# A change to a kernel

A Trainium2 kernel in Tile. Each change is traced through the code before it is run; then its result is given, and at the end why.

## The inputs

From the reference program:

~~~python
D_MODEL = 1024
BATCH = 1
SEQ = 256
DEPTH = 2
DEC_BATCH = 1
DEC_SEQ = 1024
PAST_LEN = 512
GRID_W = 64
HEAD_DIM = 64
N_Q_HEADS = 8
N_KV_HEADS = 2
Q_PER_KV = N_Q_HEADS // N_KV_HEADS
ATTN_W = N_Q_HEADS * HEAD_DIM
KV_W = N_KV_HEADS * HEAD_DIM
Q_BLOCK = 128
ROPE_THETA = 10000.0
ATTN_SCALE = HEAD_DIM ** -0.5
HY_W = 512
HY_SHORT = 3
HY_BANDS = 16
HY_EMB = 2 * HY_BANDS + 1
HY_FH = 64
HY_DECAY_MIN = math.log(100.0) / 1.5
HY_DECAY_MAX = math.log(100.0) / 0.3
LRU_W = 512
LRU_BLOCKS = 8
LRU_BS = LRU_W // LRU_BLOCKS
LRU_CONV = 4
LRU_C = 8.0
D_MIX = ATTN_W + HY_W + LRU_W
PROJ_SIZES = (ATTN_W, KV_W, KV_W, ATTN_W, HY_W, HY_W, HY_W, HY_W, LRU_W, LRU_W)
D_PROJ = sum(PROJ_SIZES)
PROJ_SPLITS = tuple(int(s) for s in np.cumsum(PROJ_SIZES)[:-1])
EPS = 1e-6
F32 = jnp.float32
kernel_name = 'hymba_flow_hybrid_step'
~~~

The reference program's inputs, by name, type and shape:

~~~text
x_prompt: float32 [1, 256, 1024]
x_sample: float32 [1, 1024, 1024]
cache_k: float32 [1, 2, 512, 2, 64]
cache_v: float32 [1, 2, 512, 2, 64]
state_lru: float32 [1, 2, 2, 512]
c: float32 [1, 1024]
c_ctx: float32 [1024]
norm_g: float32 [2, 1024]
w_ada: float32 [2, 1024, 3072]
b_ada: float32 [2, 3072]
w_in: float32 [2, 1024, 4352]
q_norm_g: float32 [2, 64]
k_norm_g: float32 [2, 64]
hy_short_w: float32 [2, 3, 1536]
hy_short_b: float32 [2, 1536]
hy_filt_w1: float32 [2, 33, 64]
hy_filt_b1: float32 [2, 64]
hy_filt_w2: float32 [2, 64, 64]
hy_filt_b2: float32 [2, 64]
hy_filt_w3: float32 [2, 64, 1024]
hy_filt_freq: float32 [2, 2, 64]
hy_filt_decay: float32 [2, 1024]
hy_bias: float32 [2, 512]
lru_conv_w: float32 [2, 4, 512]
lru_conv_b: float32 [2, 512]
lru_wa: float32 [2, 2, 8, 64, 64]
lru_ba: float32 [2, 2, 512]
lru_wx: float32 [2, 2, 8, 64, 64]
lru_bx: float32 [2, 2, 512]
lru_lambda: float32 [2, 2, 512]
w_out: float32 [2, 1536, 1024]
final_g: float32 [1024]
~~~

## The kernel

This version passes the check below. Parts that the changes do not touch are left out, as marked.

~~~python
import math
from contextlib import ExitStack
import numpy as np
import concourse.bass as bass
import concourse.tile as tile
from concourse import mybir
from concourse._compat import with_exitstack
F32 = mybir.dt.float32
F16 = mybir.dt.float16
AF = mybir.ActivationFunctionType
ALU = mybir.AluOpType
AX = mybir.AxisListType
ADD, SUB, MUL, MAX, MIN = ALU.add, ALU.subtract, ALU.mult, ALU.max, ALU.min
P = 128
DEPTH = 2
D = 1024
NL = 1024
NP = 256
T = NL + NP
PAST = 512
NK = PAST + NL + NP
GAP = 1026
W5 = 1288
CH = ((0, 512), (512, 512), (1024, 256))
KT = 8
NMIX = 12
# ... lines 27 to 35 left out
C45 = math.cos(math.pi / 4)
K1 = math.cos(math.pi / 8)
K3 = math.cos(3 * math.pi / 8)
TILES = (["k", "v"] + [f"q{h}{g}" for g in range(2) for h in "ab"] + [f"ga{i}" for i in range(4)]
         + [f"hy{n}{i}" for n in "0123" for i in range(4)] + [f"lx{i}" for i in range(4)]
# ... lines 41 to 46 stand in the diff
               ("hb", 4), ("lw", 16), ("lb", 4), ("ba", 8), ("bx", 8), ("lam", 8), ("h0", 8), ("final", 8)):
    _prm(_n, _c)
NPRM = sum(v[1] for v in PRM.values())
@with_exitstack
def hybrid_step(ctx, tc, xT, cT, w_ada, w_in, w_out, prm, fpk, w1, w2, w3, decay, ck, cv, wlru,
                feats, negt, rope, sgn, ones_h, hbias, bones, ident_in, fwl, fwp, ivl, ivp,
                yT, newk, newv, newh):
    nc = tc.nc
    cp = ctx.enter_context(tc.tile_pool(name="cp", bufs=1))
    sp = ctx.enter_context(tc.tile_pool(name="sp", bufs=1))
    wp = ctx.enter_context(tc.tile_pool(name="wp", bufs=2))
    sm = ctx.enter_context(tc.tile_pool(name="sm", bufs=2))
    ps = ctx.enter_context(tc.tile_pool(name="ps", bufs=2, space=bass.MemoryType.PSUM))
    dr = ctx.enter_context(tc.tile_pool(name="dr", bufs=1, space=bass.MemoryType.DRAM))
    V, A, G, PE = nc.vector, nc.scalar, nc.gpsimd, nc.tensor
    uid = [0]
# ... lines 63 to 69 stand in the diff
        return S("y", (P, 4, 256))
    def B(tag, shape=(P, 512), dt=F32):
        return S(tag, shape, dt)
    def PS(tag, shape=(P, 512)):
        return ps.tile(list(shape), F32, tag=tag, name=nm(tag), bufs=BUFS[tag])
    def load(dst, src):
        return nc.sync.dma_start(dst, src)
    def stt(out, a, s, b, o0=MUL, o1=ADD, eng=None):
        (eng or V).scalar_tensor_tensor(out, a, s, b, o0, o1)
    def tt(out, a, b, op, eng=None):
# ... lines 80 to 85 stand in the diff
        return t
    ident = const("ident", [P, P], ident_in)
    ones = const("ones", [P, P], ones_h)
    bo = const("bo", [P, 2, P], bones)
    pr = const("pr", [P, DEPTH, NPRM], prm)
    fp = const("fp", [P, 4], fpk)
    ngt = const("ngt", [P, 20], negt)
    cT_t = const("cT", [P, KT, 2], cT)
# ... lines 94 to 101 stand in the diff
    modv = cp.tile([P, DEPTH, 24, 2], F32, name="modv")
    sh_t = cp.tile([P, DEPTH, 8, 2], F32, name="sh_t")
    sc_t = cp.tile([P, DEPTH, 8, 2], F32, name="sc_t")
    gt_t = cp.tile([P, DEPTH, 8, 2], F32, name="gt_t")
    fin_t = cp.tile([P, 8], F32, name="fin_t")
    hba = cp.tile([P, DEPTH, 16], F32, name="hba")
    Hl = dr.tile([DEPTH, 2, 8, P, 2, 256], F32, name="Hl")
    Hp = dr.tile([DEPTH, 2, 2, P, 2, 256], F32, name="Hp")
    Xs = dr.tile([KT, P, T], F32, name="Xs")
    Qd = dr.tile([2, 2, 2, P, T], F16, name="Qd")
    Md = dr.tile([8, P, 2, T], F16, name="Md")
    k1 = [cp.tile([P, NK], F16, name=f"k1{g}") for g in range(2)]
    k2 = [cp.tile([P, NK], F16, name=f"k2{g}") for g in range(2)]
    va = [cp.tile([P, NK // P, 2, 65], F16, name=f"va{g}") for g in range(2)]
# ... lines 116 to 119 left out
    def pv(l, name, i=0):
        o, n = PRM[name]
        return pr[:, l, o + i:o + i + 1]
# ... lines 123 to 125 left out
    def small_params():
        V.tensor_scalar(fin_t, pvs(0, "final"), -0.5, None, MUL)
        for l in range(DEPTH):
            o = PRM["qga"][0]
            V.tensor_scalar(pr[:, l, o:o + 3], pr[:, l, o:o + 3], -0.5, None, MUL)
            V.tensor_scalar(hba[:, l, :], pr[:, l, PRM["ba"][0]:PRM["ba"][0] + 16], 0.5, None, MUL)
            e = sm.tile([P, 8], F32, name=nm("e"), tag="e0")
            y = sm.tile([P, 8], F32, name=nm("y"), tag="e1")
            y2 = sm.tile([P, 8], F32, name=nm("y2"), tag="e2")
            z = sm.tile([P, 8], F32, name=nm("z"), tag="e3")
# ... lines 136 to 146 left out
            tt(z, z, y, MUL)
            V.tensor_scalar(y, lam, -1.0, 0.0, MUL, MAX)
            stt(z, z, 2.0, y)
# ... lines 150 to 155 stand in the diff
            load(ft[:33, :512], feats[:, cs])
            rhs = ft[:33, :512]
            hd = B("by")
            for st, wt in ((0, w1_t), (1, w2_t)):
                p = PS("m")
                PE.matmul(p, wt, rhs, start=True, stop=True)
                y = B("by")
                k = B("by")
                y0, k0 = y[:, :512], k[:, :512]
                fr = fp[:, 2 + st:3 + st]
                V.tensor_scalar(y0, p, fp[:, st:st + 1], fr, ADD, MUL)
# ... lines 167 to 171 left out
                dst = hd if st else k0
                act(dst, y0, AF.Sin)
                rhs = dst
            load(Hd[:, cs], hd)
    def butterfly16(u, v, pre):
        mk = lambda s: Y()
        (u0, u1), (v0, v1) = u, v
# ... lines 179 to 182 left out
        stt(w[:, 0], a[:, 1], C45, v0[:, 0])
        stt(w[:, 1], a[:, 1], -C45, v0[:, 0])
# ... lines 185 to 192 left out
        stt(x[:, 0], b[:, 1], C45, v1[:, 0])
        stt(x[:, 1], b[:, 1], C45, v1[:, 0], MUL, SUB)
        stt(x[:, 2], b[:, 0], K3 / K1, b[:, 2])
        stt(x[:, 3], b[:, 2], -K3 / K1, b[:, 0])
        stt(go0[:, 1], x[:, 2], K1, x[:, 0])
        stt(go0[:, 3], x[:, 2], K1, x[:, 0], MUL, SUB)
# ... lines 199 to 224 stand in the diff
        x = PS("m", (P, 2, 256))
        for o in range(2):
            PE.matmul(x[:, o], cn[:, m[2 * o]], g[0], start=True, stop=False)
            PE.matmul(x[:, o], cn[:, m[2 * o + 1]], g[1], start=False, stop=True)
        return x
    def filter_spectra(l):
        rows = slice(64 * l, 64 * l + 64)
        for hf in range(2):
            w3_t = B("by", (P, 2, 256))
            load(w3_t[rows], w3[rows].rearrange("p (w c) -> p w c", w=2)[:, :, 256 * hf:256 * hf + 256])
            dec = B("by", (P, 2, 256))
            load(dec, bass.AP(tensor=decay.tensor, offset=decay.offset + l * 1024 + 256 * hf,
                              ap=[[0, P], [512, 2], [1, 256]]))
            for kind in (1, 0):
                nb = (16, 4)[kind]
                base = (0, 2048)[kind]
# ... lines 241 to 247 stand in the diff
                        bw = int(j >= nb // 2)
                        if j4 % 2 == 0:
                            p = PS("m", (P, 2, 256))
                        PE.matmul(p[:, j4 % 2], hd[rows, P * j4:P * j4 + P], w3_t[rows, bw], start=True, stop=True)
# ... lines 252 to 257 stand in the diff
                        V.memset(F[0][0:1, 2], 0.0)
                    act(E, F[b4], AF.Abs)
                    if b4 == 0:
# ... lines 261 to 275 stand in the diff
                if kind == 0:
                    u = [Y(), Y()]
# ... lines 278 to 284 stand in the diff
                    tt(u[:, 2:4], F[0][:, 0:2], F[0][:, 2:4], SUB)
                    w = Y()
                    tt(w[:, 0], u[:, 0], u[:, 1], ADD)
                    tt(w[:, 1], u[:, 0], u[:, 1], SUB)
                    gs = {0: (w[:, 0], w[:, 1]), 1: (u[:, 2], u[:, 3])}
                for q, g in gs.items():
                    x = spectrum(g, q, (fwl, fwp)[kind])
# ... lines 292 to 297 stand in the diff
            ada.sc = sc
            th = sm.tile([P, KT, 2], F32, name="th_c")
            act(th, cT_t, AF.Tanh, scale=0.5)
            V.tensor_scalar(th, th, 0.5, 0.5, MUL, ADD)
            tt(sc, th, cT_t, MUL)
        W = 1024 if l == 0 else 512
        for c in range(3072 // W):
            if l == 0:
                p = [PS("s"), PS("s")]
            else:
                p = [PS("acc")]
            for k in range(KT):
                wt = Y().rearrange("p a b -> p (a b)") if l == 0 else B("bn")
                load(wt[:, :W], w_ada[l, k, :, W * c:W * c + W])
                for i, pi in enumerate(p):
                    PE.matmul(pi[:2], sc[:, k], wt[:, 512 * i:512 * i + 512], start=(k == 0), stop=(k == KT - 1))
            for i, pi in enumerate(p):
                row = B("ba" if l == 0 else "bn")
                V.tensor_copy(row[:2, :512], pi[:2])
                pt = PS("o" if l == 0 else "acc")
                for j in range(4):
                    PE.transpose(pt[:, 2 * j:2 * j + 2], row[:2, P * j:P * j + P], ident[:2, :2])
                o = W // P * c + 4 * i
                b = pr[:, l, PRM["b_ada"][0] + o:PRM["b_ada"][0] + o + 4]
                tt(modv[:, l, o:o + 4], pt[:, :8].rearrange("p (a b) -> p a b", b=2),
                   b[:, :, None].to_broadcast([P, 4, 2]), ADD)
            if (c + 1) * W == 2048:
                ada_in(l)
            yield
        V.tensor_scalar(gt_t[:, l], modv[:, l, 16:24], 1.0 / SW, None, MUL)
# ... lines 328 to 332 left out
    def rstd_m2(out, ss, n):
        f = ss.shape[-1]
        y = B("bn")[:, :f]
        t = B("bn")[:, :f]
# ... lines 337 to 339 left out
        tt(y, y, t, MUL)
        tt(y, y, t, MUL)
# ... lines 342 to 350 stand in the diff
                act(d, x, AF.Square)
            else:
                sq = B("bn")[:, :n]
                act(sq, x, AF.Square)
                tt(d, d, sq, ADD, eng)
        def rstd(self, c0, n):
            p = PS("m")
            PE.matmul(p[:, :n], ones, self.at(c0, n), start=True, stop=True)
            r = B("bn")
            rstd_m2(r[:, :n], p[:, :n], D)
            return r[:, :n]
    def make_h(l, xs, sq):
        h = [S("h", (P, 2, W5), F16) for _ in range(KT)]
        def scale(c0, n):
            r = sq.rstd(c0, n)
            for i in range(KT):
                x = xs[i][:, c0:c0 + n]
                tt(x, x, r, MUL)
        if l == 0:
            make_h.ada = ada(0)
            next(make_h.ada)
            for c0, n in CH:
                scale(c0, n)
            filter_hidden()
            next(make_h.ada)
        for c0, n in CH:
            if l:
                scale(c0, n)
            s = 0 if c0 < NL else 1
            for i in range(KT):
                x = xs[i][:, c0:c0 + n]
                hi, lo = h[i][:, 0, c0:c0 + n], h[i][:, 1, c0:c0 + n]
                act(hi, x, AF.Identity, scale=sc_t[:, l, i, s:s + 1], bias=sh_t[:, l, i, s:s + 1])
# ... lines 384 to 394 stand in the diff
        return hi, lo
    def inproj(*a):
        for _ in inproj_steps(*a):
            pass
    def proj(w, h, c0, n):
# ... lines 400 to 410 stand in the diff
            evac(c0, n, proj(w, h, c0, n))
            yield
    def raw_chunk(t, acc, n):
        act(t[:, :n], acc, AF.Copy, scale=ISU)
# ... lines 415 to 417 left out
    def padded(dst):
        G.memset(dst[:, 0:1], 0.0)
        G.memset(dst[:, 1025:1027], 0.0)
        G.memset(dst[:, 1283:1285], 0.0)
        return lambda c0, n, a: act(dst[:, c0 + 1 + 2 * (c0 >= NL):c0 + 1 + 2 * (c0 >= NL) + n], a, AF.Copy, scale=ISU)
    def gated(dst):
        def f(c0, n, a):
            d = dst[:, c0:c0 + n]
            act(d, a, AF.Tanh, scale=0.5 * ISU)
            stt(d, d, 1.0, a, ADD, MUL)
        return f
    GS = 0.5 * ISU
    def conv(u, taps, bias):
        t = S("a")
        for a, b, o in ((0, NL, 0), (NL, T, GAP - NL)):
            act(t[:, a:b], u[:, a + o:b + o], AF.Identity, scale=taps[0], bias=bias)
            for j in range(1, len(taps)):
                stt(t[:, a:b], u[:, a + o + j:b + o + j], taps[j], t[:, a:b])
        return t
    def mix_split(m):
        mx = S("a", (P, 2, W5), F16)
        act(mx[:, 0, :T], m[:, :T], AF.Copy)
        tt(mx[:, 1, :T], m[:, :T], mx[:, 0, :T], SUB, G)
        return mx
    def park(i, m):
        for c0, n in CH:
            t = B("ba", (P, 2, 512), F16)
# ... lines 445 to 458 stand in the diff
            for c0, n in CH:
                for z, dst, bo_ in ((0, ta, 4 * d + i), (1, ti, 8 + 4 * d + i)):
# ... lines 461 to 478 stand in the diff
            L, Q = slice(0, NL), slice(NL, T)
            if d:
                L, Q = slice(NL - 1, None, -1), slice(T - 1, NL - 1, -1)
            V.tensor_tensor_scan(ta[:, L], a[:, L], ti[:, L], h0, MUL, ADD)
            V.tensor_tensor_scan(ta[:, Q], a[:, Q], ti[:, Q], 0.0, MUL, ADD)
# ... lines 484 to 512 stand in the diff
                p = PS("m", (P, 2, 256))
            for i in range(2):
# ... lines 515 to 520 stand in the diff
            nq = (8, 2)[kind]
            if kind:
                pos_k = {0: 0, 1: 1}
            else:
# ... lines 525 to 530 stand in the diff
                tt(w[:, 1], zt[2][:, 0], zt[2][:, 1], SUB)
                gs = {0: (w[:, 0], w[:, 1]), 1: (zt[2][:, 0], zt[2][:, 1])}
# ... lines 533 to 556 stand in the diff
                return vv[pos_k[q] // 2][:, pos_k[q] % 2, :, P:2 * P]
            def CS(q):
                return vv[pos_k[q] // 2][:, pos_k[q] % 2]
            if kind == 1:
                t = S("y", (P, 4, 2, P))
                tt(t[:, 0], C(0), Sn(0), ADD)
                tt(t[:, 1], C(0), Sn(0), SUB)
                for i in range(2):
                    tt(ys[i][:, NL:NL + P], t[:, 0, i], C(1)[:, i], ADD)
                    tt(ys[i][:, NL + P:T], t[:, 1, i], Sn(1)[:, i], ADD)
                continue
            mk = lambda s: S("y", (P, 4, 2, P))
# ... lines 569 to 571 left out
            ae = mk("ae")
            tt(ae[:, 0], t[:, 0], C(4), ADD)
# ... lines 574 to 579 stand in the diff
            tt(t[:, 2], C(2), C(6), SUB)
            tt(t[:, 3], Sn(2), Sn(6), ADD)
# ... lines 582 to 592 stand in the diff
            tt(m[:, 0], CS(1), CS(7), SUB)
# ... lines 594 to 599 stand in the diff
            stt(cc[:, 1], mc(1), K3 / K1, mc(0))
            stt(cc[:, 3], mc(0), K3 / K1, mc(1), MUL, SUB)
            stt(ss[:, 1], psn(0), K3 / K1, psn(1))
# ... lines 603 to 614 stand in the diff
                for j in range(1, 4):
                    w = C45 if j == 2 else K1
# ... lines 617 to 631 stand in the diff
            load(t[i][:, :n], rope[:, i, c0:c0 + n])
        return t[0][:, :n], t[1][:, :n]
    def head_rstd(srcs, kind, n):
        p = PS("s")
        for i, t in enumerate(srcs):
            sq = B("bn")
            act(sq[:, :n], t, AF.Square)
            PE.matmul(p[:, :n], bo[:, kind], sq[:, :n], start=(i == 0), stop=(i == len(srcs) - 1))
        r = B("bn")
        rstd_m2(r[:, :n], p[:, :n], 64)
        return r[:, :n]
    def kv(l, h):
        wk, wv = w_proj(l, "k"), w_proj(l, "v")
        def place(kk, c0, n):
            for g in range(2):
                for o in range(2):
                    src = slice(64 * o + 32 * g, 64 * o + 32 * g + 32)
                    load(k1[g][32 * o:32 * o + 32, c0:c0 + n], kk[src, 0, :n])
                    load(k1[g][64 + 32 * o:96 + 32 * o, c0:c0 + n], kk[src, 1, :n])
                    load(k2[g][32 * o:32 * o + 32, c0:c0 + n], kk[src, 0, :n])
        ckt = B("ba")
        load(ckt, ck[l])
        kc = S("f", (P, 2, PAST), F16)
        act(kc[:, 0], ckt, AF.Copy)
        tt(kc[:, 1], ckt, kc[:, 0], SUB, G)
        place(kc, 0, PAST)
        for g in range(2):
            cvt = B("ba", (P, 4, 64))
            load(cvt, cv[l, :, :, g])
            act(va[g][:, 0:4, 0, 0:64], cvt, AF.Copy)
            tt(va[g][:, 0:4, 1, 0:64], cvt, va[g][:, 0:4, 0, 0:64], SUB, G)
        for c0, n in CH:
# ... lines 664 to 669 stand in the diff
                sw = B("bn")
                load(sw[0:64, :n], x[64:128])
                load(sw[64:128, :n], x[0:64])
                cos, sin = ropes(c0, n)
                tt(x, x, cos, MUL)
                stt(sw[:, :n], sw[:, :n], sg, sin, MUL, MUL)
                tt(x, x, sw[:, :n], ADD)
            else:
                load(newk[l], x)
            act(kk[:, 0, :n], x, AF.Copy)
# ... lines 680 to 685 stand in the diff
            m = n // P
            for j in range(m):
                PE.transpose(p[:, j], v[:, P * j:P * j + P], ident)
# ... lines 689 to 693 left out
    def queries(l, g, h):
        wa, wb = w_proj(l, f"qa{g}"), w_proj(l, f"qb{g}")
# ... lines 696 to 702 stand in the diff
            if c0 < NL:
                cos, sin = ropes(c0, n)
                t0, t1 = B("bn")[:, :n], B("bn")[:, :n]
                tt(t0, b, sin, MUL)
                tt(t1, a, sin, MUL, G)
                tt(a, a, cos, MUL)
                tt(b, b, cos, MUL)
                tt(a, a, t0, SUB)
                tt(b, b, t1, ADD)
            for o, q in enumerate((a, b)):
                d = pq[:, o]
                act(d[:, 0, :n], q, AF.Copy)
                tt(d[:, 1, :n], q, d[:, 0, :n], SUB, G)
                for x in range(2):
                    load(Qd[g, o, x, :, c0:c0 + n], d[:, x, :n])
    def q_load(pair):
        g = pair // 2
        q1, q2 = S("a", (P, 2, W5), F16), S("a", (P, 2, W5), F16)
        for e in range(2):
            r = 32 * ((2 * pair + e) % 4)
            src = slice(r, r + 32)
            for o in range(2):
                load(q1[32 * o:32 * o + 32, e, :T], Qd[g, o, 0, src])
                load(q1[64 + 32 * o:96 + 32 * o, e, :T], Qd[g, o, 0, src])
                load(q2[32 * o:32 * o + 32, e, :T], Qd[g, o, 1, src])
# ... lines 728 to 755 left out
    def scores(st, e, c0, last):
# ... lines 757 to 760 left out
        for s2 in range(0, ns, 2):
# ... lines 762 to 771 left out
            hi = pt[:, 0, k:k + 2]
# ... lines 773 to 778 left out
            else:
                G.tensor_scalar(hi, x, 1.0, 0.0, MUL, ADD)
            tt(pt[:, 1, k:k + 2], x, hi, SUB, V if how[1] == "V" else G)
        return pts
    def values(st, e, c0, pts, ob):
        g = st[0]
        s0, ns = (0, 12) if c0 < NL else (12, 2)
        o = PS("o", (P, 2, 65))
        for qt in range(2):
            for s in range(ns):
                for n, (a, b) in enumerate(((0, 0), (0, 1), (1, 0))):
                    PE.matmul(o[:, qt], pts[s // 4][:, a, s % 4, P * qt:P * qt + P], va[g][:, s0 + s, b],
                              start=(s == 0 and n == 0), stop=(s == ns - 1 and n == 2))
        ri = sm.tile([P, 2, 1], F32, tag="ri", name=nm("ri"))
        V.reciprocal(ri, o[:, :, 64:65])
        tt(ob[:, :, e], o[:, :, 0:64], ri.to_broadcast([P, 2, 64]), MUL)
    def emit_out(ob, gate, c0):
        p = PS("o")
        for qt in range(2):
            PE.transpose(p[:, P * qt:P * qt + P], ob[:, qt].rearrange("p a b -> p (a b)"), ident)
        g = gate[:, c0:c0 + 256]
        stt(g, p[:, :256], GS, g, MUL, MUL)
    def first_max(st):
        st[0] = q_load(0)
        for i in range(20):
# ... lines 804 to 823 stand in the diff
                for i in range(2 * k, 2 * k + 2):
                    q_max(st[pair + 1], i)
                if k == 9:
                    q_finish(st[pair + 1])
            pts = scores(st[pair], e, c0, pair == 3)
            if e == 0:
                ob = B("ba", (P, 2, 2, 64))
            if prev is not None:
                values(*prev[0])
                if prev[0][1]:
                    emit_out(prev[0][4], gates[prev[1]], prev[0][2])
# ... lines 835 to 851 stand in the diff
                load(xi[:, :n], (xT if l == 0 else Xs)[d, :, c0:c0 + n])
# ... lines 853 to 870 stand in the diff
        load(t[:, :T], xT[i])
        xs.append(t)
    sq = Squares()
    for i in range(KT):
        for c0, n in CH:
            sq.add(i, xs[i][:, c0:c0 + n], c0, n, G if c0 else V)
    for l in range(DEPTH):
# ... lines 878 to 902 stand in the diff
            x = xs[i][:, c0:c0 + n]
            stt(x, x, fin_t[:, i:i + 1], r, MUL, MUL)
            load(yT[i, :, c0:c0 + n], x)
def _dft(Q):
    N, hq = 128 * Q, Q // 2
    p, r, r6 = np.arange(128.0)[:, None], np.arange(128.0)[None, :], np.arange(64.0)[None, :]
    fw, iv = np.zeros((hq, 128, 4, 128)), np.zeros((hq, 128, 2, 256))
# ... lines 910 to 914 left out
    iv[0, :64, 0, :128], iv[0, 64:, 0, 128:] = 2 / N * np.cos(a0.T), 2 / N * np.cos(a8.T)
    iv[0, :64, 1, :128], iv[0, 64:, 1, 128:] = -2 / N * np.sin(a0.T), -2 / N * np.sin(a8.T)
    iv[0, 0, 0, :128] /= 2
    iv[0, 0, 1, :128] = alt / N
    for q in range(1, hq):
        a = 2 * np.pi * p * (q + Q * r) / N
        fw[q, :, 0], fw[q, :, 1], fw[q, :, 2] = np.cos(a), -np.sin(a), -np.cos(a)
        iv[q, :, 0] = 2 / N * np.concatenate([np.cos(a.T), -np.sin(a.T)], 1)
        iv[q, :, 1] = 2 / N * np.concatenate([-np.sin(a.T), -np.cos(a.T)], 1)
    return fw.astype(np.float32), iv.astype(np.float32)
# ... lines 925 to 933 left out
def _layout(I):
# ... lines 935 to 937 left out
    o["xT"] = np.concatenate([a["x_sample"][0], a["x_prompt"][0]], 0).T.reshape(8, 128, T)
    o["cT"] = np.stack([a["c"][0], a["c_ctx"]], -1).reshape(8, 128, 2).transpose(1, 0, 2)
    o["w_ada"] = a["w_ada"].reshape(DEPTH, 8, 128, 3072)
# ... lines 941 to 945 left out
    for i in range(4):
        r = lambda b: list(range(b + 128 * i, b + 128 * i + 128))
        cols[f"ga{i}"] = r(768)
        for n in range(4):
            cols[f"hy{n}{i}"] = r(1280 + 512 * n)
        cols[f"lx{i}"], cols[f"gl{i}"] = r(3328), r(3840)
    perm = np.concatenate([cols[n] for n in TILES])
# ... lines 953 to 960 stand in the diff
        pk[:, l, s:s + n] = v
    col = lambda v, n: v.reshape(n, 128).T
    for l in range(DEPTH):
# ... lines 964 to 969 left out
        put(l, "sw", col(a["hy_short_w"][l], 36))
        put(l, "sb", col(a["hy_short_b"][l], 12))
        put(l, "hb", col(a["hy_bias"][l], 4))
        put(l, "lw", a["lru_conv_w"][l].reshape(4, 4, 128).transpose(2, 1, 0).reshape(128, 16))
        put(l, "lb", col(a["lru_conv_b"][l], 4))
        put(l, "ba", col(a["lru_ba"][l], 8))
# ... lines 976 to 980 left out
    o["fpk"] = np.stack([a["hy_filt_b1"].reshape(128), a["hy_filt_b2"].reshape(128),
                         a["hy_filt_freq"][:, 0].reshape(128), a["hy_filt_freq"][:, 1].reshape(128)], 1)
    o["w1"] = a["hy_filt_w1"].transpose(1, 0, 2).reshape(33, 128)
    w2 = np.zeros((128, 128), f32)
# ... lines 985 to 993 left out
    wl = np.zeros((DEPTH, 4, 128, 4, 128), f32)
# ... lines 995 to 1001 left out
    fl, tl = _feats(NL)
# ... lines 1003 to 1008 left out
    cs = np.stack([np.cos(ang.astype(np.float64)), np.sin(ang.astype(np.float64))], 1).astype(f32)
# ... lines 1010 to 1021 left out
def kernel(**inputs):
# ... lines 1023 to 1027 left out
    for name in _ARGS:
        v = np.ascontiguousarray(lay[name])
        arrays[f"in_{name}"] = v
        args.append(nc.dram_tensor(f"in_{name}", v.shape, mybir.dt.from_np(v.dtype), kind="ExternalInput").ap())
    for name, shape in _OUTS:
        args.append(nc.dram_tensor(f"out_{name}", shape, F32, kind="ExternalOutput").ap())
# ... lines 1034 to 1042 left out
~~~

## The check

Each version is built for the chip and then run in the instruction-level simulator with its race detector on. The run must end, and the outputs must be finite and agree with the reference within bounds. A version can fail by a data race, a semaphore race, a deadlock, NaN or inf, wrong values, a read of memory that it has not written, or a refusal by the build. The simulator fills memory that was never written with NaN and refuses most reads of bytes that still belong to an earlier tile. Tile gives a tile its slot at its first write; tiles of one tag take their slots in the order in which the code first writes them, while other ready work may be reordered; a deadlock over slots is found when the kernel is built.

## Change 1, to the kernel above

~~~diff
--- before.py
+++ after.py
@@ -41,6 +41,7 @@
          + [f"gl{i}" for i in range(4)])
 TIDX = {n: i for i, n in enumerate(TILES)}
 PRM = {}
+R_FS, R_FS1, R_H0, R_H1, R_FM, N_G = 2.0, 3.5, 1.4, 2.5, 1.2, (4, 2)
 def _prm(name, n):
     PRM[name] = (sum(v[1] for v in PRM.values()), n)
 for _n, _c in (("norm_g", 8), ("b_ada", 24), ("qga", 1), ("qgb", 1), ("kg", 1), ("sw", 36), ("sb", 12),
@@ -63,7 +64,7 @@
     def nm(s):
         uid[0] += 1
         return f"{s}_{uid[0]}"
-    BUFS = {"h": 8, "f": 4, "a": 8, "y": 8, "by": 7, "bn": 4, "ba": 2, "acc": 2, "s": 2, "o": 2, "m": 2}
+    BUFS = {"h": 8, "f": 4, "a": 8, "y": 8, "by": 6, "ld": 4, "bn": 4, "ba": 2, "acc": 2, "s": 2, "o": 2, "m": 2}
     def S(tag, shape=(P, W5), dt=F32):
         return sp.tile(list(shape), dt, tag=tag, name=nm(tag), bufs=BUFS[tag])
     def Y():
@@ -80,6 +81,21 @@
         (eng or V).tensor_tensor(out, a, b, op)
     def act(out, a, f, scale=1.0, bias=0.0):
         A.activation(out, a, f, bias=bias, scale=scale)
+    def weave(main, *sides):
+        have = [0.0] * len(sides)
+        for _ in main:
+            for i, (g, rate) in enumerate(sides):
+                have[i] += rate
+                while have[i] >= 1.0:
+                    have[i] -= 1.0
+                    next(g, None)
+    def drain(*gens):
+        for g in gens:
+            for _ in g:
+                pass
+    def chain(*gens):
+        for g in gens:
+            yield from g
     def const(name, shape, src, dt=F32):
         t = cp.tile(list(shape), dt, name=name)
         load(t, src)
@@ -94,8 +110,6 @@
     sg = const("sg", [P, 1], sgn)
     eps_t = cp.tile([P, 1], F32, name="eps_t")
     V.memset(eps_t, EPS)
-    w1_t = const("w1", [33, P], w1)
-    w2_t = const("w2", [P, P], w2)
     lr_sp = cp.tile([P, DEPTH, 2, 8], F32, name="lr_sp")
     ninv = cp.tile([P, DEPTH, 2, 4], F32, name="ninv")
     Hd = dr.tile([P, 2560], F32, name="Hd")
@@ -150,6 +164,10 @@
             V.tensor_scalar(lr_sp[:, l, 0], z, -4.0, None, MUL)
             V.tensor_scalar(lr_sp[:, l, 1], z, 4.0, None, MUL)
     def filter_hidden():
+        w12 = B("ld", (P, 2, P))
+        w1_t, w2_t = w12[:33, 0], w12[:, 1]
+        load(w1_t, w1)
+        load(w2_t, w2)
         for c in range(5):
             cs = slice(512 * c, 512 * c + 512)
             ft = B("by")
@@ -199,26 +217,26 @@
         stt(go1[:, 1], x[:, 3], K1, x[:, 1])
         stt(go1[:, 3], x[:, 3], K1, x[:, 1], MUL, SUB)
         s = mk(pre + "s")
-        tt(s, u0, u1, ADD)
-        tt(u0, u0, u1, SUB)
+        tt(s, u0, u1, ADD, G)
+        tt(u0, u0, u1, SUB, G)
         d = u0
         ge0, ge1 = mk(pre + "e0"), mk(pre + "e1")
         t = mk(pre + "t")
-        tt(t[:, 0:2], s[:, 0:2], s[:, 2:4], ADD)
-        tt(ge0[:, 2:4], s[:, 0:2], s[:, 2:4], SUB)
-        tt(ge0[:, 0], t[:, 0], t[:, 1], ADD)
-        tt(ge0[:, 1], t[:, 0], t[:, 1], SUB)
-        tt(t[:, 2], d[:, 1], d[:, 3], SUB)
-        tt(t[:, 3], d[:, 1], d[:, 3], ADD)
+        tt(t[:, 0:2], s[:, 0:2], s[:, 2:4], ADD, G)
+        tt(ge0[:, 2:4], s[:, 0:2], s[:, 2:4], SUB, G)
+        tt(ge0[:, 0], t[:, 0], t[:, 1], ADD, G)
+        tt(ge0[:, 1], t[:, 0], t[:, 1], SUB, G)
+        tt(t[:, 2], d[:, 1], d[:, 3], SUB, G)
+        tt(t[:, 3], d[:, 1], d[:, 3], ADD, G)
         stt(ge1[:, 0], t[:, 2], C45, d[:, 0])
         stt(ge1[:, 2], t[:, 2], -C45, d[:, 0])
         stt(ge1[:, 1], t[:, 3], C45, d[:, 2])
-        stt(ge1[:, 3], t[:, 3], C45, d[:, 2], MUL, SUB)
+        stt(ge1[:, 3], t[:, 3], C45, d[:, 2], MUL, SUB, G)
         return {1: (go0[:, 0], go0[:, 1]), 7: (go0[:, 2], go0[:, 3]), 3: (go1[:, 0], go1[:, 1]),
                 5: (go1[:, 2], go1[:, 3]), 0: (ge0[:, 0], ge0[:, 1]), 4: (ge0[:, 2], ge0[:, 3]),
                 2: (ge1[:, 0], ge1[:, 1]), 6: (ge1[:, 2], ge1[:, 3])}
     def spectrum(g, q, src):
-        cn = B("by", (P, 4, P))
+        cn = B("ld", (P, 4, P))
         n = 4 if q == 0 else 3
         load(cn[:, :n], src[q, :, :n])
         m = (0, 1, 2, 3) if q == 0 else (0, 1, 1, 2)
@@ -241,7 +259,7 @@
                 F = [Y() for _ in range(nb // 4)]
                 for b4 in range(nb // 4):
                     E = Y()
-                    hd = B("by", (P, 512))
+                    hd = B("ld", (P, 512))
                     load(hd[rows], Hd[rows, base + 512 * b4:base + 512 * b4 + 512])
                     for j4 in range(4):
                         j = 4 * b4 + j4
@@ -252,6 +270,7 @@
                         act(E[:, j4], dec[:, bw], AF.Exp, scale=ngt[:, 16 * kind + j:16 * kind + j + 1])
                         if j4 % 2 == 1:
                             tt(F[b4][:, j4 - 1:j4 + 1], p, E[:, j4 - 1:j4 + 1], MUL)
+                            yield
                     if b4 == nb // 8 and nb == 16:
                         V.memset(F[b4][0:1, 0], 0.0)
                     if nb == 4:
@@ -261,15 +280,15 @@
                         ac = E
                     else:
                         tt(ac, ac, E, ADD, G)
-                tt(ac[:, 0:2], ac[:, 0:2], ac[:, 2:4], ADD, G)
-                tt(ac[:, 0], ac[:, 0], ac[:, 1], ADD, G)
+                tt(ac[:, 0:2], ac[:, 0:2], ac[:, 2:4], ADD)
+                tt(ac[:, 0], ac[:, 0], ac[:, 1], ADD)
                 p = PS("m", (P, 2, 256))
                 for i in range(2):
                     PE.matmul(p[:, 0, 2 * i:2 * i + 2], ac[:, 0, P * i:P * i + P], ones[:, :2], start=True, stop=True)
                 for i in range(2):
                     V.reciprocal(ninv[:, l, kind, 2 * hf + i:2 * hf + i + 1], p[:, 0, 2 * i:2 * i + 1])
                 PE.matmul(p[0:2, 1], ones[:, 0:2], ac[:, 0], start=True, stop=True)
-                lag = sm.tile([1, 256], F32, tag="lag", name=nm("lag"), bufs=1)
+                lag = B("ld")[0:1, :256]
                 load(lag, hbias[:, l, 256 * hf:256 * hf + 256])
                 tt(lag, p[0:1, 1], lag, MUL)
                 tt(F[0][0:1, 0], F[0][0:1, 0], lag, ADD)
@@ -278,7 +297,9 @@
                     for i in range(2):
                         tt(u[i], F[i], F[2 + i], ADD)
                         tt(F[2 + i], F[i], F[2 + i], SUB)
+                    yield
                     gs = butterfly16(u, F[2:], "f")
+                    yield
                 else:
                     u = Y()
                     tt(u[:, 0:2], F[0][:, 0:2], F[0][:, 2:4], ADD)
@@ -292,6 +313,7 @@
                     h = B("by", (P, 2, 256))
                     act(h, x, AF.Copy)
                     load((Hl, Hp)[kind][l, hf, q], h)
+                    yield
     def ada(l):
         sc = cp.tile([P, KT, 2], F32, name=f"silu_c{l}") if l == 0 else ada.sc
         if l == 0:
@@ -342,9 +364,9 @@
         stt(out, y, -3.0, t, ADD, MUL)
     class Squares:
         def __init__(self):
-            self.acc = [Y().rearrange("p a b -> p (a b)"), Y().rearrange("p a b -> p (a b)")]
+            self.acc = {c0: B("by") for c0, n in CH}
         def at(self, c0, n):
-            return self.acc[0][:, c0:c0 + n] if c0 < NL else self.acc[1][:, c0 - NL:c0 - NL + n]
+            return self.acc[c0][:, :n]
         def add(self, i, x, c0, n, eng):
             d = self.at(c0, n)
             if i == 0:
@@ -384,11 +406,11 @@
                 V.tensor_scalar(x, x, sc_t[:, l, i, s:s + 1], sh_t[:, l, i, s:s + 1], MUL, ADD)
                 tt(lo, x, hi, SUB, V if i % 4 == 3 else G)
         return h
-    def split_w(src, shape):
-        raw = wp.tile([P, KT * P], F32, tag="wr", name=nm("wr"))[:, :shape]
+    def split_w(src):
+        raw = wp.tile([P, 512], F32, tag="wr", name=nm("wr"), bufs=2)
         load(raw, src)
-        hi = wp.tile([P, KT * P], F16, tag="wh", name=nm("wh"), bufs=3)[:, :shape]
-        lo = wp.tile([P, KT * P], F16, tag="wl", name=nm("wl"), bufs=3)[:, :shape]
+        hi = wp.tile([P, 512], F16, tag="wh", name=nm("wh"), bufs=6)
+        lo = wp.tile([P, 512], F16, tag="wl", name=nm("wl"), bufs=6)
         G.tensor_scalar(raw, raw, SW, 0.0, MUL, ADD)
         act(hi, raw, AF.Copy)
         tt(lo, raw, hi, SUB, G)
@@ -400,11 +422,11 @@
         acc = PS("acc")
         for k in range(KT):
             for j, (wi, x) in enumerate(((0, 0), (0, 1), (1, 0))):
-                PE.matmul(acc[:, :n], w[wi][:, P * k:P * k + P], h[k][:, x, c0:c0 + n],
+                PE.matmul(acc[:, :n], w[k // 4][wi][:, P * (k % 4):P * (k % 4) + P], h[k][:, x, c0:c0 + n],
                           start=(k == 0 and j == 0), stop=(k == KT - 1 and j == 2))
         return acc[:, :n]
     def w_proj(l, name):
-        return split_w(w_in[l, TIDX[name]], KT * P)
+        return [split_w(w_in[l, TIDX[name], :, 512 * i:512 * i + 512]) for i in range(2)]
     def inproj_steps(l, name, h, evac):
         w = w_proj(l, name)
         for c0, n in CH:
@@ -445,14 +467,22 @@
             act(t[:, 0, :n], m[:, c0:c0 + n], AF.Copy)
             tt(t[:, 1, :n], m[:, c0:c0 + n], t[:, 0, :n], SUB, G)
             load(Md[i, :, :, c0:c0 + n], t[:, :, :n])
-    def lru(l, i, h):
-        u = S("f")
-        inproj(l, f"lx{i}", h, padded(u))
-        gate = S("f")
-        inproj(l, f"gl{i}", h, gated(gate))
+    def lru_in(l, i, h, out):
+        u, gate = S("f"), S("f")
+        out.append((u, gate))
+        wu, wg = w_proj(l, f"lx{i}"), w_proj(l, f"gl{i}")
+        eu, eg = padded(u), gated(gate)
+        for c0, n in CH:
+            eu(c0, n, proj(wu, h, c0, n))
+            yield
+            eg(c0, n, proj(wg, h, c0, n))
+            yield
+    def lru_post(l, i, out):
+        u, gate = out[i]
         xc = conv(u, [pv(l, "lw", 4 * i + j) for j in range(4)], pv(l, "lb", i))
-        wt = B("ba", (P, 4, P))
+        wt = B("ld", (P, 4, P))
         load(wt, wlru[l, i])
+        yield
         st = []
         for d in range(2):
             ta, ti = S("a"), S("a")
@@ -461,18 +491,20 @@
                     p = PS("s")
                     PE.matmul(p[:, :n], wt[:, 2 * d + z], xc[:, c0:c0 + n], start=True, stop=True)
                     act(dst[:, c0:c0 + n], p[:, :n], AF.Tanh, scale=0.5, bias=hba[:, l, bo_:bo_ + 1])
+                yield
             s_, n_ = lr_sp[:, l, 0, 4 * d + i:4 * d + i + 1], lr_sp[:, l, 1, 4 * d + i:4 * d + i + 1]
             a = S("a")
             act(a[:, :T], ta[:, :T], AF.Exp, scale=s_, bias=s_)
             act(ta[:, :T], ta[:, :T], AF.Tanh, scale=n_, bias=n_)
             a2 = S("a")
-            act(a2[:, :T], a[:, :T], AF.Square)
+            tt(a2[:, :T], a[:, :T], a[:, :T], MUL, G)
+            stt(ti[:, :T], ti[:, :T], 1.0, xc[:, :T], ADD, MUL)
             stt(ta[:, :T], a2[:, :T], 1.0, ta[:, :T], ADD, MUL)
-            stt(ti[:, :T], ti[:, :T], 1.0, xc[:, :T], ADD, MUL)
             st.append((a, ta, ti))
-        ys = []
+            yield
         for d, (a, ta, ti) in enumerate(st):
             act(ta[:, :T], ta[:, :T], AF.Sqrt, scale=0.25)
+        ys = []
         for d, (a, ta, ti) in enumerate(st):
             tt(ti[:, :T], ti[:, :T], ta[:, :T], MUL)
             h0 = pv(l, "h0", 4 * d + i)
@@ -484,29 +516,32 @@
             e = NL if d else T - 1
             load(newh[l, d, i], ta[:, e:e + 1])
             ys.append(ta)
+            yield
         m = ys[0]
         tt(m[:, :T], ys[0][:, :T], ys[1][:, :T], ADD)
         stt(m[:, :T], m[:, :T], GS, gate[:, :T], MUL, MUL)
-        return m
-    def hyena_in(l, hf, h, side=iter(())):
+        yield
+        park(4 + i, m)
+        yield
+    def hyena_in(l, hf, h, out):
         zs, xg = [], []
         for i in (2 * hf, 2 * hf + 1):
-            cs = []
-            for n in range(3):
-                u = S("f")
-                for _ in inproj_steps(l, f"hy{n}{i}", h, padded(u)):
-                    next(side, None)
-                cs.append(conv(u, [pv(l, "sw", 12 * j + 4 * n + i) for j in range(3)], pv(l, "sb", 4 * n + i)))
+            us, cs = {}, {}
+            for n in (2, 1, 0):
+                us[n] = S("f")
+                yield from inproj_steps(l, f"hy{n}{i}", h, padded(us[n]))
+            for n in (2, 1, 0):
+                cs[n] = conv(us[n], [pv(l, "sw", 12 * j + 4 * n + i) for j in range(3)], pv(l, "sb", 4 * n + i))
+                if n == 1:
+                    tt(cs[1][:, :T], cs[1][:, :T], cs[2][:, :T], MUL)
             gate = S("f")
-            for _ in inproj_steps(l, f"hy3{i}", h, gated(gate)):
-                next(side, None)
-            z = cs[1]
-            tt(z[:, :T], cs[1][:, :T], cs[2][:, :T], MUL)
+            yield from inproj_steps(l, f"hy3{i}", h, gated(gate))
             stt(cs[0][:, :T], cs[0][:, :T], GS, gate[:, :T], MUL, MUL)
-            zs.append(z)
+            zs.append(cs[1])
             xg.append(cs[0])
-        return zs, xg
-    def hyena(l, hf, zs, xg):
+        out.append((zs, xg))
+    def hyena_post(l, hf, out):
+        zs, xg = out[hf]
         zt = [Y() for _ in range(3)]
         for j in range(10):
             if j % 2 == 0:
@@ -515,6 +550,7 @@
                 PE.transpose(p[:, j % 2, P * i:P * i + P], zs[i][:, P * j:P * j + P], ident)
             if j % 2:
                 act(zt[j // 4][:, j % 4 - 1:j % 4 + 1], p, AF.Copy)
+                yield
         ys = [S("a") for _ in range(2)]
         pos = {0: 0, 4: 1, 2: 2, 6: 3, 1: 4, 7: 5, 3: 6, 5: 7}
         for kind in (1, 0):
@@ -525,6 +561,7 @@
                 pos_k = pos
             if kind == 0:
                 gs = butterfly16(zt[:2], zt[:2], "z")
+                yield
             else:
                 w = Y()
                 tt(w[:, 0], zt[2][:, 0], zt[2][:, 1], ADD)
@@ -533,24 +570,26 @@
             vv = [S("y", (P, 2, 2, 256)) for _ in range(nq // 2)]
             for q, g in gs.items():
                 x = spectrum(g, q, (fwl, fwp)[kind])
-                ht = B("by", (P, 2, 256))
+                ht = B("ld", (P, 2, 256))
                 load(ht, (Hl, Hp)[kind][l, hf, q])
+                iv = B("ld", (P, 2, 256))
+                load(iv, (ivl, ivp)[kind][q])
                 pr1 = B("by", (P, 2, 256))
                 pr2 = B("by", (P, 2, 256))
                 tt(pr1, x, ht, MUL)
                 tt(pr2, x, ht[:, ::-1], MUL)
+                yield
                 y = B("by", (P, 2, 256))
-                tt(y[:, 0], pr1[:, 0], pr1[:, 1], SUB)
-                tt(y[:, 1], pr2[:, 0], pr2[:, 1], ADD)
+                tt(y[:, 0], pr1[:, 0], pr1[:, 1], SUB, G)
+                tt(y[:, 1], pr2[:, 0], pr2[:, 1], ADD, G)
                 if q == 0:
                     V.tensor_copy(y[0:1], pr1[0:1])
-                iv = B("by", (P, 2, 256))
-                load(iv, (ivl, ivp)[kind][q])
                 vp = PS("m", (P, 2, 256))
                 for i in range(2):
                     for o in range(2):
                         PE.matmul(vp[:, i], y[:, o, P * i:P * i + P], iv[:, o], start=(o == 0), stop=(o == 1))
                 act(vv[pos_k[q] // 2][:, pos_k[q] % 2], vp, AF.Copy)
+                yield
             def C(q):
                 return vv[pos_k[q] // 2][:, pos_k[q] % 2, :, 0:P]
             def Sn(q):
@@ -574,6 +613,7 @@
             tt(ae[:, 2], t[:, 0], C(4), SUB)
             tt(ae[:, 1], t[:, 1], Sn(4), ADD)
             tt(ae[:, 3], t[:, 1], Sn(4), SUB)
+            yield
             ao = mk("ao")
             tt(ao[:, 0], C(2), C(6), ADD)
             tt(ao[:, 2], Sn(2), Sn(6), SUB)
@@ -582,11 +622,13 @@
             tt(ao[:, 1], t[:, 2], t[:, 3], ADD)
             tt(ao[:, 3], t[:, 3], t[:, 2], SUB)
             e0, e1 = mk("e0"), ae
+            yield
             for o in range(2):
                 tt(e0[:, 2 * o], ae[:, 2 * o], ao[:, 2 * o], ADD)
                 tt(e1[:, 2 * o], ae[:, 2 * o], ao[:, 2 * o], SUB)
                 stt(e0[:, 2 * o + 1], ao[:, 2 * o + 1], C45, ae[:, 2 * o + 1])
                 stt(e1[:, 2 * o + 1], ao[:, 2 * o + 1], -C45, ae[:, 2 * o + 1])
+            yield
             m, pl = S("y", (P, 2, 2, 256)), S("y", (P, 2, 2, 256))
             tt(pl[:, 0], CS(1), CS(7), ADD)
             tt(pl[:, 1], CS(3), CS(5), ADD)
@@ -594,6 +636,7 @@
             tt(m[:, 1], CS(3), CS(5), SUB)
             pc, psn = (lambda k: pl[:, k, :, 0:P]), (lambda k: pl[:, k, :, P:2 * P])
             mc, ms = (lambda k: m[:, k, :, 0:P]), (lambda k: m[:, k, :, P:2 * P])
+            yield
             cc, ss = mk("cc"), mk("ss")
             tt(cc[:, 0], pc(0), pc(1), ADD)
             tt(cc[:, 2], pc(0), pc(1), SUB)
@@ -603,12 +646,14 @@
             stt(ss[:, 3], psn(1), -K3 / K1, psn(0))
             tt(ss[:, 2], ms(0), ms(1), ADD)
             tt(ss[:, 0], ms(0), ms(1), SUB)
+            yield
             b0, b1 = t, ao
             for j in range(1, 4):
                 tt(b0[:, j], cc[:, j], ss[:, j], ADD)
                 tt(b1[:, j], ss[:, j], cc[:, j], SUB)
             for i in range(2):
                 y = ys[i]
+                yield
                 blk = lambda j: y[:, P * j:P * j + P]
                 tt(blk(0), e0[:, 0, i], cc[:, 0, i], ADD)
                 tt(blk(4), e1[:, 0, i], ss[:, 0, i], ADD)
@@ -617,15 +662,15 @@
                     stt(blk(j), b0[:, j, i], w, e0[:, j, i])
                     k = 8 - j
                     stt(blk(k), b1[:, j, i], w, e1[:, k - 4, i])
-        out = []
         for i in range(2):
+            yield
             ch = 2 * hf + i
             y = ys[i]
             act(y[:, :NL], y[:, :NL], AF.Copy, scale=ninv[:, l, 0, ch:ch + 1])
             act(y[:, NL:T], y[:, NL:T], AF.Copy, scale=ninv[:, l, 1, ch:ch + 1])
             tt(y[:, :T], y[:, :T], xg[i][:, :T], MUL)
-            out.append(y)
-        return out
+            yield
+            park(ch, y)
     def ropes(c0, n):
         t = [B("ba") for _ in range(2)]
         for i in range(2):
@@ -664,6 +709,7 @@
             raw = S("f", (P, 2, 512))
             kk = S("f", (P, 2, 512), F16)
             x = raw_chunk(raw[:, 0], proj(wk, h, c0, n), n)
+            yield
             r = head_rstd([x], 1, n)
             stt(x, x, pv(l, "kg"), r, MUL, MUL)
             if c0 < NL:
@@ -680,6 +726,7 @@
             tt(kk[:, 1, :n], x, kk[:, 0, :n], SUB, G)
             place(kk, PAST + c0, n)
             v = raw_chunk(raw[:, 1], proj(wv, h, c0, n), n)
+            yield
             if c0 >= NL:
                 load(newv[l], v)
             p = PS("o", (P, 4, 2, 64))
@@ -696,7 +743,9 @@
         for c0, n in CH:
             raw, pq = S("f", (P, 2, 512)), S("f", (P, 2, 2, 512), F16)
             a = raw_chunk(raw[:, 0], proj(wa, h, c0, n), n)
+            yield
             b = raw_chunk(raw[:, 1], proj(wb, h, c0, n), n)
+            yield
             r = head_rstd([a, b], 0, n)
             stt(a, a, pv(l, "qga"), r, MUL, MUL)
             stt(b, b, pv(l, "qgb"), r, MUL, MUL)
@@ -804,20 +853,18 @@
             q_max(st[0], i)
             yield
         q_finish(st[0])
-    def attention(l, h, st):
-        gates = [S("f") for _ in range(4)]
-        for i in range(2):
-            inproj(l, f"ga{i}", h, gated(gates[i]))
-        fl = (x for i in (2, 3) for x in inproj_steps(l, f"ga{i}", h, gated(gates[i])))
-        fl2 = ada(1) if l == 0 else iter(())
+        yield
+    def gate_steps(l, h, gates, which):
+        for i in which:
+            gates[i] = S("f")
+            yield from inproj_steps(l, f"ga{i}", h, gated(gates[i]))
+    def attention(l, h, st, gates, fill, every):
         units = [(p, c0, e) for p in range(4) for c0 in range(0, T, 256) for e in range(2)]
         prev, mix = None, []
         for n, (pair, c0, e) in enumerate(units):
             k = n % 10
-            if n % 4 == 3:
-                next(fl, None)
-            if n % 4 == 1:
-                next(fl2, None)
+            if n % every == 0:
+                next(fill, None)
             if pair < 3:
                 if k == 0:
                     st[pair + 1] = q_load(pair + 1)
@@ -835,17 +882,14 @@
                     if prev[0][2] == T - 256:
                         mix.append(mix_split(gates[prev[1]]))
             prev = ((st[pair], e, c0, pts, ob), pair)
-        for _ in fl2:
-            pass
+        drain(fill)
         values(*prev[0])
         emit_out(prev[0][4], gates[3], prev[0][2])
         mix.append(mix_split(gates[3]))
         return mix
-    def outproj(l, mix):
-        xn = []
-        sq = Squares()
+    def outproj(l, mix, xn, sq):
         for d in range(KT):
-            w = [split_w(w_out[l, d, i], 6 * P) for i in range(2)]
+            w = [split_w(w_out[l, d, :, 512 * i:512 * i + 512]) for i in (1, 2, 0)]
             xo = S("f" if d < 4 else "a")
             for c0, n in CH:
                 xi = B("bn")
@@ -853,18 +897,18 @@
                 acc = PS("acc")
                 for ki in range(NMIX):
                     k = (ki + 4) % NMIX
-                    hi, lo = w[k // 6]
-                    cs = slice(P * (k % 6), P * (k % 6) + P)
+                    hi, lo = w[ki // 4]
+                    cs = slice(P * (k % 4), P * (k % 4) + P)
                     for j, (wt, x) in enumerate(((hi, 0), (hi, 1), (lo, 0))):
                         PE.matmul(acc[:, :n], wt[:, cs], mix[k][:, x, c0:c0 + n],
                                   start=(ki == 0 and j == 0), stop=(ki == NMIX - 1 and j == 2))
                 s = 0 if c0 < NL else 1
                 stt(xo[:, c0:c0 + n], acc[:, :n], gt_t[:, l, d, s:s + 1], xi[:, :n])
                 sq.add(d, xo[:, c0:c0 + n], c0, n, V)
+                yield
             if l == 0:
                 load(Xs[d], xo[:, :T])
             xn.append(xo)
-        return xn, sq
     xs = []
     for i in range(KT):
         t = S("f" if i < 4 else "a")
@@ -878,25 +922,34 @@
         h = make_h(l, xs, sq)
         if l == 0:
             small_params()
-        for i in range(4):
-            park(4 + i, lru(l, i, h))
-            if l == 0:
-                next(make_h.ada, None)
-        filter_spectra(l)
-        st = {}
-        for hf in range(2):
-            zx = hyena_in(l, hf, h, first_max(st) if hf else iter(()))
-            if hf == 0:
-                kv(l, h)
-            queries(l, hf, h)
-            for i, m in enumerate(hyena(l, hf, *zx)):
-                park(2 * hf + i, m)
-        mix = attention(l, h, st)
+        out = []
+        fs = filter_spectra(0) if l == 0 else iter(())
+        weave(lru_in(l, 0, h, out), (fs, R_FS))
+        if l == 0:
+            drain(make_h.ada)
+        for i in range(1, 4):
+            weave(lru_in(l, i, h, out), (lru_post(l, i - 1, out), 2.2), (fs, R_FS))
+        post = lru_post(l, 3, out)
+        hout = []
+        weave(hyena_in(l, 0, h, hout), (post, 1.6), (fs, R_FS))
+        drain(post, fs)
+        post = hyena_post(l, 0, hout)
+        weave(chain(kv(l, h), queries(l, 0, h), hyena_in(l, 1, h, hout)), (post, R_H0))
+        drain(post)
+        st, gates = {}, [None] * 4
+        post, fm = hyena_post(l, 1, hout), first_max(st)
+        weave(chain(queries(l, 1, h), gate_steps(l, h, gates, range(N_G[l]))), (post, R_H1), (fm, R_FM))
+        drain(fm, post)
+        fill = chain(ada(1) if l == 0 else iter(()), gate_steps(l, h, gates, range(N_G[l], 4)))
+        mix = attention(l, h, st, gates, fill, 4 if l == 0 else 3)
         for i in range(8):
             m = S("h", (P, 2, W5), F16)
             load(m[:, :, :T], Md[i])
             mix.append(m)
-        xs, sq = outproj(l, mix)
+        xs, sq = [], Squares()
+        fs = filter_spectra(1) if l == 0 else iter(())
+        weave(outproj(l, mix, xs, sq), (fs, R_FS1))
+        drain(fs)
     for c0, n in CH:
         r = sq.rstd(c0, n)
         for i in range(KT):
@@ -953,8 +1006,7 @@
     w = a["w_in"][:, :, perm].reshape(DEPTH, 8, 128, len(TILES), 128)
     o["w_in"] = w.transpose(0, 3, 2, 1, 4).reshape(DEPTH, len(TILES), 128, 1024)
     w = a["w_out"].reshape(DEPTH, NMIX, 128, 8, 128)
-    w = w.transpose(0, 3, 2, 1, 4).reshape(DEPTH, 8, 128, 2, NMIX * 64)
-    o["w_out"] = w.transpose(0, 1, 3, 2, 4)
+    o["w_out"] = w.transpose(0, 3, 2, 1, 4).reshape(DEPTH, 8, 128, NMIX * 128)
     pk = np.zeros((128, DEPTH, NPRM), f32)
     def put(l, name, v):
         s, n = PRM[name]
~~~

### Trace

1. The hunks in order.
- Constants: rates and `N_G`.
- `BUFS`: `by` 7 to 6, new `ld` 4.
- New helpers `weave`, `drain`, `chain`.
- `w1_t`, `w2_t` leave `cp` for one `ld` tile.
- `butterfly16`: ten `tt` and one `stt` to `G`.
- `spectrum`: `cn` to `ld`.
- `filter_spectra`: a generator, `hd` and `lag` to `ld`, two reductions to V.
- `Squares`: three `by` tiles instead of two `y`.
- `split_w`: 512-column pieces, `wr` 2, `wh`/`wl` 6.
- `proj`, `outproj`, the `w_out` layout: new indices.
- `lru` and `hyena`: each split into an input and a post generator; square on G.
- `kv`, `queries`, `first_max`, `attention`, `outproj`: generators or filler-fed.
- The driver weaves all of them.

2. Space. `by` loses 2048 bytes per partition, and `ld` adds 4 x 2048 = 8192. `wr` goes from 2 x 4096 to 2 x 2048, so -4096. `wh` and `wl` go from 3 x 2048 to 6 x 1024, unchanged. `w1_t` and `w2_t` give back 512 each, and `lag` 1024. The sum is -2048 + 8192 - 4096 - 1024 - 1024 = 0, so the footprint is that of the version before.

3. Weight indices. `w_proj` gives halves 0:512 and 512:1024, and `proj` takes `w[k // 4]` at `P * (k % 4)`: k=0 half 0 column 0, k=4 half 1 column 0, k=7 half 1 column 384. In `outproj`, blocks come in order (1, 2, 0). ki=0 gives k=4, `w[0]` = block 1, column 0; ki=7 gives k=11, `w[1]` = block 2, column 384; ki=11 gives k=3, `w[2]` = block 0. The host layout is now [l, d, p, 12*128], so column 512*i is block 4i. The numbers agree. Live halves: `lru_in` holds four of six; outproj takes three per d.

4. Filter weights. `w12[:33, 0]` is [33, 128] and `w12[:, 1]` is [128, 128]; both are loaded before the matmuls, and the unwritten 33.. rows of plane 0 are not read. Before `filter_hidden`, `scale` has run over all three chunks, so the three `by` tiles of `sq` are free. Its live `by` set is ft, y, k and hd, within six.

5. Does each `lru_post` finish before the loop forgets it? Its yields: 1 after `load(wt...)`, then (3 + 1) x 2 = 8, then 2 scans, 1 after m, 1 after `park`: 13. `lru_in` yields 6 times, and 6 x 2.2 = 13.2, so 13 calls are made. The 13th executes `park(4 + i, m)`. Nothing is lost, though there is no spare call.

6. Tag `f`, four slots. With lru_in(1) beside post(0): u0, gate0, u1, gate1 = 4. u2 is written only after post(0) is complete. In `hyena_in(l, 0)`, us[2] makes three with u3 and gate3. us[1] comes after 3 main steps, when post has had 4 calls and u3 has had its last read in conv. us[0] comes after 6 main steps: gate3, us2, us1, us0 = 4. The hy3 gate comes after 9 main steps, when post has ended. It fits.

7. Tag `a`, eight slots. One post needs xc, then ta, ti, a, a2 twice: nine allocations, but the first a2 is dead after `stt(ta...)`, so the ninth has a slot. Beside hyena_post(0), xg0 2 and ys 2 remain. hyena_in(1) reaches its first convs after 21 main steps, making 7. The second group would make 9, but it comes after 12 + 21 = 33 main steps, or 46 post calls. hyena_post has 5 + 4 + 17 + 5 + 2 + 4 = 37 yields, so it is over by then. In the last weave, zs 2, xg 2, ys 2 and q_load(0) 2 make at most 8.

8. Tag `y`. After lru_in(0), fs has had 12 calls: 2 for the kind 1 pairs, 2 spectra, 8 for the kind 0 pairs. Held are F 4, ac and E: six. `drain(make_h.ada)` uses one Y at a time in the other two. In outproj, Squares no longer uses `y`. In hyena_post, four gs tiles and four vv tiles fill eight; neither kv, queries, hyena_in nor gate_steps takes `y` in the printed lines.

9. Tags `by` and `ld`. outproj with fs(1): sq 3, w3_t, dec, and one h whose store frees it: 6. This is tight, but h is complete before each yield. hyena_post uses pr1, pr2, y; then nothing else takes `by` beside it. `ld`: wt plus hd, or cn and lag, is under 4; cn, ht, iv are 3, and cn dies with the spectrum matmuls.

10. PSUM. Is any bank held across a yield while others take the tag? The `m` tile in filter_spectra is consumed by `tt(F[b4]...)` before its yield, x by `tt(pr2...)`, and vp by `act`. acc is evacuated before each yield. The new G operands (s, u0, u1, ge0, ge1, t, pr1, pr2, y, a, a2) are all SBUF tiles, so the Trainium skill's ban on GpSimd with PSUM (PSUM page) is respected. `stt(..., MUL, SUB, G)` sends a scalar_tensor_tensor to GpSimd. The helper has an `eng` parameter for this, but the Trainium skill does not say whether that engine takes the instruction; this remains open.

11. Ordering of data. first_max uses pair 0, g = 0, written by queries(l, 0), which was drained earlier; the queries(l, 1) beside it write Qd[1]. kv precedes it. Hl and Hp of layer 0 are complete at `drain(post, fs)`, and those of layer 1 at `drain(fs)` after outproj. ada(0) makes two yields in make_h, and the drain does the third and gt_t, before outproj. ada(1) has 10 calls for its 6 chunks plus the end, then `drain(fill)`.

12. Gates for l = 1: `fill` is called at n = 0, 3, ..., 15 for the six chunks, and emit_out for pair 2 starts after n = 20. Both gates are written in time. For l = 0 all four are made before attention and hold the four `f` slots, as before.

13. Values. hyena_in multiplies cs[1] by cs[2] after both convs. The order of ti and ta in lru_post is independent. Squaring by a*a on G is the same function. `Squares.at` is called only with the CH starts 0, 512, 1024. The q_max body and parts of scores are left out; their tags cannot be checked beside the new neighbours.

14. Weighing: no fault was followed to an end. The riskiest new accesses are the tight tags: `by` in outproj with fs(1), closed by `load((Hl, Hp)[kind][l, hf, q], h)` before the yield, and `a` in the last weave at up to 8. A slot deadlock from unseen lines of q_max, or a refusal of the GpSimd `stt`, would be the next likeliest result. The forecast is a pass.

Verdict before the run: it passes the check (chance of passing: 77 in 100).

### Result

The version was refused by the build.

~~~text
ValueError: I-1168: Engine Pool is invalid for TensorScalarPtr instruction. Must be DVE. A scalar_tensor_tensor runs only on the Vector engine (DVE), and the compiler refuses the program. Use nc.vector.scalar_tensor_tensor
  line 91, in weave: next(g, None)
  line 301, in filter_spectra: gs = butterfly16(u, F[2:], "f")
  line 234, in butterfly16: stt(ge1[:, 3], t[:, 3], C45, d[:, 2], MUL, SUB, G)
  line 79, in stt: (eng or V).scalar_tensor_tensor(out, a, s, b, o0, o1)
~~~

## Trying a fix

Step 10 left exactly this question open. The message settles it: `stt(ge1[:, 3], t[:, 3], C45, d[:, 2], MUL, SUB, G)` at line 234 reaches Pool through `stt`, and I-1168 requires DVE. No other printed `stt` passes `G`; the ten changed `tt` calls are `tensor_tensor`.

~~~diff
--- before.py
+++ after.py
@@ -232,5 +232,5 @@
         stt(ge1[:, 2], t[:, 2], -C45, d[:, 0])
         stt(ge1[:, 1], t[:, 3], C45, d[:, 2])
-        stt(ge1[:, 3], t[:, 3], C45, d[:, 2], MUL, SUB, G)
+        stt(ge1[:, 3], t[:, 3], C45, d[:, 2], MUL, SUB)
         return {1: (go0[:, 0], go0[:, 1]), 7: (go0[:, 2], go0[:, 3]), 3: (go1[:, 0], go1[:, 1]),
                 5: (go1[:, 2], go1[:, 3]), 0: (ge0[:, 0], ge0[:, 1]), 4: (ge0[:, 2], ge0[:, 3]),
~~~

Without `G`, the helper falls back to `V`, as for the other three planes of `ge1`. Operands, tiles and first-write order stay the same, so the space total does not move. The build stopped inside the first filter generator, so later slot use is untested: `by` at six in `outproj`, `a` at up to eight in the last weave, and the left-out lines of `q_max`. The recounted printed tags fit, which makes a pass likely. Chance of passing: 83 in 100.

The patched version passed the check.

The run confirms that the one refused call was the whole fault for this check; the patched version was not run on a chip. The patch cures the fault and gives up only the move of that one operation to `G`. "the ten changed `tt` calls" is false: the diff moves eight `tt` calls in `butterfly16`. They stay on `G`, and no other printed `stt` needs mending.

## Why change 1 failed

The rule comes from the message: a `scalar_tensor_tensor` runs only on the Vector engine. Before the change this call named no engine, so the helper's fallback to `V` kept it within the rule. The eight `tt` calls moved with it use `tensor_tensor`; they stand on `G` in the passing version.

On a chip. The build refuses this version, so no program exists and nothing reaches a chip.

The trace in hindsight. Step 10 quoted the deciding call, `stt(..., MUL, SUB, G)`, and saw that the helper has an `eng` parameter. It then left the legality open, and step 14 ranked a refusal only as a next likeliest result behind a pass. A parameter of a helper says nothing about what an engine accepts. The printed code hints at the limit: `butterfly16` moved eight `tt` calls but only one `stt`, and every other printed `stt` call omits `eng`, while `tt` and `tensor_scalar` are often sent to `G`. That is a hint and no proof; the rule itself had to be known.

Step 1 miscounts the move: the diff sends eight `tt` calls of `butterfly16` to `G`, not ten, beside the one `stt`. The miscount does not bear on the refusal. The tight tags that step 14 feared held: the patched version passed.

To carry over. When a change moves a call to another engine, check the instruction behind the helper for that engine: on this build `scalar_tensor_tensor` is refused on GpSimd although `tensor_tensor` is accepted there.
